# A change to a kernel

A Trainium2 kernel in raw Bass. Each change is traced through the code before it is run; then its result is given, and at the end why.

## The inputs

From the reference program:

~~~python
D_MODEL = 1024
BATCH = 1
SEQ = 256
DEPTH = 2
HEAD_DIM = 64
H_A = 8
KV_RANK = 128
H_IDX = 8
D_IDX = 64
TOPK_MAX = 256
H_B = 8
Q_BLOCK = 128
N_BUCKETS = 32
T5_MAX_DIST = 128
G_C = 8
CHUNK = 128
C_WIDTH = G_C * HEAD_DIM
G_D = 8
D_WIDTH = G_D * HEAD_DIM
CONV_W = 3
D_FF = 2816
N_EVEN = (DEPTH + 1) // 2
N_ODD = DEPTH // 2
ALPHA = (2.0 * DEPTH) ** 0.25
BETA = (8.0 * DEPTH) ** -0.25
LN_EPS = 1e-5
EVEN_WIDTHS = (H_A * HEAD_DIM, KV_RANK, H_IDX * D_IDX, D_IDX, H_IDX,
               H_B * HEAD_DIM, H_B * HEAD_DIM, H_B * HEAD_DIM, H_B)
ODD_WIDTHS = (C_WIDTH, C_WIDTH, D_WIDTH, D_WIDTH, D_WIDTH)
EVEN_PROJ = sum(EVEN_WIDTHS)
ODD_PROJ = sum(ODD_WIDTHS)
EVEN_MIX = H_A * HEAD_DIM + H_B * HEAD_DIM
ODD_MIX = C_WIDTH + D_WIDTH
F32 = jnp.float32
N_MIXERS = 4
GRID_W = 64
MEM_LEN = 256
NORM_EPS = 1e-6
ATT_HEADS = 16
ATT_KV_HEADS = 4
ATT_HEAD_DIM = D_MODEL // ATT_HEADS
ATT_Q_W = ATT_HEADS * ATT_HEAD_DIM
ATT_KV_W = ATT_KV_HEADS * ATT_HEAD_DIM
WINDOW = 128
def setup_inputs(seed=0):
    out = dict(first_inputs(seed))
    for name, value in second_inputs(seed + 1).items():
        if name != "x":
            out[name + "_2"] = value
    return out
def setup_inputs(seed=0):
    import zlib
    import numpy as np
    out = dict(_drawn_inputs(seed))
    spreads = {}
    factors = {'od_sgu_g': 25.086,
     'a_sink_2': 8.0,
     'b_lb_logits_2': 8.0,
     'ffn_conv_b_2': 3.322,
     'od_sgu_b': 2.695}
    for name, (base, spread) in spreads.items():
        noise = np.random.default_rng([zlib.crc32(name.encode()), seed]).standard_normal(out[name].shape)
        drawn = base * np.exp(spread * noise) if base else spread * noise
        out[name] = jnp.asarray(drawn.astype(out[name].dtype))
    for name, factor in factors.items():
        out[name] = (out[name] * factor).astype(out[name].dtype)
    return out
~~~

## The kernel

This version passes the check below. Parts that the changes do not touch are left out, as marked.

~~~python
from contextlib import ExitStack
import numpy as np
import concourse.bass as bass
from concourse import mybir
F32 = mybir.dt.float32
F32R = mybir.dt.float32r
BF16 = mybir.dt.bfloat16
I32 = mybir.dt.int32
ALU = mybir.AluOpType
ACT = mybir.ActivationFunctionType
AX = mybir.AxisListType
ALPHA = 4.0 ** 0.25
# ... lines 13 to 19 left out
def schedule():
    s, first, fills = [], {}, []
    def add(name, n, w=2048, at=0, ends=None, key=None):
# ... lines 23 to 26 left out
        up, down = ("up1", "down1") if kind == 1 else ("up2", "down2")
# ... lines 28 to 41 left out
    fill(("mem_k", 0))
    ffn(0, 1, 0)
    fill(("mem_k", 1))
# ... lines 45 to 49 left out
    fill(("mem_v", 1), ("mem_k", 2))
# ... lines 51 to 55 left out
    fill(("mem_k", 3))
# ... lines 57 to 61 left out
    add("hg_t", 16)
# ... lines 63 to 68 left out
SCHED, FIRST, FILL = schedule()
NTILE = len(SCHED)
SPLIT = [m for m in range(NTILE) if SCHED[m][0][:3] != "mem"]
PLACE = {m: i for i, m in enumerate(SPLIT)}
DONE = [0] * NTILE
_n = 0
for _m in range(NTILE):
    _n += SCHED[_m][3]
    DONE[_m] = _n
for _m in range(NTILE - 2, -1, -1):
    if SCHED[_m][3] == 0:
        DONE[_m] = DONE[_m + 1]
def ffn_up(k, j):
    return FIRST["ffn", k] + (j if j < 2 else 3 * (j // 2) - 1 + j % 2 if j < 20 else j + 8)
def ffn_down(k, d):
# ... lines 84 to 93 stand in the diff
NEXT = [l + len(f) + 1 for l, f in zip(LAST, FILL)]
MS0 = {"even": 0, 0: 8, "odd": 30, 1: 38, "window": 60, 2: 72, "hgrn": 94, 3: 106}
CC = {}
_n = 0
for _name, _w in (("ident", 128), ("cmf", 128), ("tril", 128), ("m64", 256), ("ones", 256), ("m1", 512),
# ... lines 99 to 102 left out
PC = {}
# ... lines 104 to 111 left out
        self.sem, self.n = sem, 0
    def up(self):
        self.n += 1
        return self.sem
# ... lines 116 to 120 left out
        self.at += n
        assert self.at <= ARENA, self.at
        return self.ar[:, a:a + n]
# ... lines 124 to 131 stand in the diff
        def sem(name):
            return ctx.enter_context(nc.semaphore("s_" + name))
        def mark(name):
# ... lines 135 to 153 left out
        bank = [ctx.enter_context(nc.psum_tensor(f"ps{i}", [128, 512], F32)) for i in range(8)]
# ... lines 155 to 158 left out
        gb2 = gb[:, :, :].rearrange("p a d -> p (a d)")
# ... lines 160 to 168 left out
        ident = C("ident")
# ... lines 170 to 173 left out
        d_skw, d_bh, d_wk, d_wv = sem("d_skw"), sem("d_bh"), sem("d_wk"), sem("d_wv")
# ... lines 175 to 178 left out
        w_hi, w_lo_p, w_lo_v, w_done = sem("w_hi"), sem("w_lo_p"), sem("w_lo_v"), sem("w_done")
        dv, aa, pp = mark("dv"), mark("aa"), mark("pp")
# ... lines 181 to 187 left out
        xh, xs0, xs1, xr, sq = mark("xh"), mark("xs0"), mark("xs1"), mark("xr"), mark("sq")
# ... lines 189 to 192 left out
        def load(m):
            name, i, w, _ = SCHED[m]
            o = m - NRAW
# ... lines 196 to 205 stand in the diff
                return
            sp.dma_start(raw[m % NRAW][:, 0:w], T[name][i]).then_inc(w_land[m % NRAW], 16)
        def landed(engine, m):
            engine.wait_ge(w_land[m % NRAW], 16 * (m // NRAW + 1))
        def parts_of(m):
            return whi[PLACE[m] % NSPLIT], wlo[PLACE[m] % NSPLIT]
        def high_part(m):
            if m in PLACE:
                p, w = PLACE[m], SCHED[m][2]
                if m == 0:
                    ac.wait_ge(d_w0, 16)
                    ac.activation(whi[0][:, 0:1024], raw[0][:, 0:1024], ACT.Copy).then_inc(w_hi0)
                    landed(ac, 0)
                    ac.activation(whi[0][:, 1024:2048], raw[0][:, 1024:2048], ACT.Copy).then_inc(w_hi)
                    return
                landed(ac, m)
                if p >= NSPLIT:
                    ac.wait_ge(w_done, DONE[SPLIT[p - NSPLIT]])
                ac.activation(parts_of(m)[0][:, 0:w], raw[m % NRAW][:, 0:w], ACT.Copy).then_inc(w_hi)
        def low_part_pool(m):
# ... lines 226 to 237 stand in the diff
                    ve.wait_ge(w_hi0, 1)
                    ve.tensor_tensor(lo[:, a], r[:, a], hi[:, a].bitcast(F32), ALU.subtract).then_inc(w_lo0)
                    ve.wait_ge(w_hi, 1)
# ... lines 241 to 247 stand in the diff
                high_part(ahead["act"])
                ahead["act"] += 1
        def pool_weights(m):
# ... lines 251 to 253 left out
        def dve_weights(m):
            while ahead["dve"] <= min(m, NTILE - 1):
                low_part_dve(ahead["dve"])
                ahead["dve"] += 1
        def sp_weights(m):
            while ahead["sp"] <= min(m, NTILE - 1):
                load(ahead["sp"])
                ahead["sp"] += 1
# ... lines 262 to 268 stand in the diff
            S = XS if S is None else S
            if m == 0:
                pe.wait_ge(w_lo0, 1)
                hi, lo = parts_of(0)
            else:
                hi, lo = weights(m)
            for i in range(SCHED[m][2] // 1024):
# ... lines 276 to 278 left out
                for k in range(8):
                    if ready and i == 0:
                        ready(k)
                    c = slice(1024 * i + 128 * k, 1024 * i + 128 * k + 128)
                    pe.matmul(d, hi[:, c], S[:, k, 0:256], start=(k == 0), stop=False)
                    pe.matmul(d, hi[:, c], S[:, k, 256:512], start=False, stop=False)
                    last = pe.matmul(d, lo[:, c], S[:, k, 0:256], start=False, stop=(k == 7))
            last.then_inc(w_done)
        def accumulate(tiles, S, ks, n, accs, ready, first, last):
            per = 2048 // n
            c = min(n, 512)
            times = SCHED[tiles[-1]][3]
            got = [(i,) + parts_of(m) for i, m in enumerate(tiles)]
            seen = -1
            whole = list(range((n + 511) // 512))
            for tt in range(2):
                if times < 4:
                    parts = [(got, whole)]
                elif tt == 0:
# ... lines 298 to 300 left out
                for some, hs in parts:
                    for i, hi, lo in some:
# ... lines 303 to 305 left out
                        for j in range(per):
# ... lines 307 to 312 left out
                            for p, (x, w) in enumerate(((sh, hi), (sh, lo), (sl, hi))):
                                for h in hs:
                                    ins = pe.matmul(accs[tt][h][:, 0:c], x, w[:, n * j + c * h:n * j + c * h + c],
                                                    start=(begin and p == 0), stop=(end and p == 2))
                    if times == 4 and len(hs) == 1:
                        ins.then_inc(w_done)
                if times == 2 or (times == 1 and tt == 1):
                    ins.then_inc(w_done)
# ... lines 321 to 335 left out
        def no_wait(k, tt=0):
            return None
        def ms_high(chunk, src):
            ac.activation(MS[:, chunk, 0:256], src, ACT.Copy).then_inc(ms_hi.up())
        def ms_low(chunk, src):
            ve.wait_ge(ms_hi.sem, ms_lo.n + 1)
            ve.tensor_tensor(MS[:, chunk, 256:512], src, MS[:, chunk, 0:256].bitcast(F32),
                             ALU.subtract).then_inc(ms_lo.up())
        def root_dve(dst, src, scale, eps):
            ve.wait_ge(dv.sem, dv.n)
            ve.tensor_scalar(dst, src, scale, eps, ALU.mult, ALU.add).then_inc(nv.up())
        def root_ready():
            ve.wait_ge(nr.sem, nv.n)
        def root_pool(dst):
            po.wait_ge(nv.sem, nr.n + 1)
            po.tensor_tensor(dst, dst, mhalf, ALU.pow).then_inc(nr.up())
        def newton(dst, src, scale, eps, between=lambda: None):
            n = src.shape[1]
            a, b, y = nw[:, 0:n], nw[:, 16:16 + n], dst
            ve.tensor_scalar(a, src, scale, eps, ALU.mult, ALU.add).then_inc(dv.up())
# ... lines 356 to 373 left out
        def acc_done(n, tt, h):
            return DONE[LAST[n]] - 3 + 2 * tt + h
        def xr_at(n, tt, h):
            return 4 * n + 2 * tt + h + 1
        def half_rows(h):
            return slice(512 * h, 512 * h + 512)
        def turn_bank(tt, q):
            return bank[4 + q if tt == 0 else 2 + q]
        def norm_pe(n):
            if n == 0:
                pe.transpose(bank[7][0:32, 0:128], pc[:, PC["rg"][0]:PC["rg"][1]], ident).then_inc(g_tp.up())
            rows = xn if n < 3 else yb
            for tt in range(2):
                for f, i, j in CUTS[n][tt]:
                    fill_pe(n, f, i, j)
                for q in range(2):
                    o = turn_bank(tt, q)
                    if n < 3:
                        pe.wait_ge(xr.sem, xr_at(n, tt, q))
                    else:
                        pe.wait_ge(ly.sem, 4 * (n - 3) + 2 * tt + q + 1)
                    for i in range(4):
                        k = 4 * q + i
                        last = pe.transpose(o[:, 128 * i:128 * i + 128], rows[:, tt, 128 * k:128 * k + 128], ident)
                    last.then_inc(tp.up())
            for f, i, j in CUTS[n][2]:
# ... lines 400 to 402 left out
        def fill_pe(n, f, first, end):
            m = FILL[n][f]
            name, i = SCHED[m][0], SCHED[m][1]
            w = raw[m % NRAW]
            if first == 0:
                landed(pe, m)
            for x in range(first, end):
                if name == "mem_k":
                    b, k = x // 8, x % 8
                    last = pe.matmul(key_bank(n)[:, 256 * b:256 * b + 256], w[:, 1024 * b + 128 * k:1024 * b + 128 * k + 128],
                                     MEM[:, k, :], start=(k == 0), stop=(k == 7))
# ... lines 414 to 419 left out
            if end == (16 if name == "mem_k" else 8):
                last.then_inc(w_done)
        def fill_act(n):
            for f, m in enumerate(FILL[n]):
                name, i = SCHED[m][0], SCHED[m][1]
                if name == "mem_k":
                    ac.wait_ge(w_done, DONE[m])
                    ac.activation(MK[i // 2][:, 512 * (i % 2):512 * (i % 2) + 512], key_bank(n)[:, :], ACT.Copy).then_inc(f_out.up())
                elif i in (0, 3):
                    ac.wait_ge(w_done, DONE[m])
                    for tt in range(2):
                        ac.activation(MV[i // 2][:, 512 * tt:512 * tt + 512], bank[6 + tt][:, :], ACT.Copy).then_inc(f_out.up())
        def fill_dve(n):
            if n == 3:
                ve.wait_ge(w_done, DONE[FILL[n][0]])
                for tt in range(2):
                    c = slice(512 * tt, 512 * tt + 512)
# ... lines 437 to 445 left out
        def xs_act(n, tt):
            for q in range(2):
                hi, lo, bv = xs_views(tt, q)
                ac.wait_ge(tp.sem, 4 * n + 2 * tt + q + 1)
                ac.activation(hi, bv, ACT.Copy).then_inc(xh.up())
        def xs_dve(n, tt):
            for q in range(2):
                hi, lo, bv = xs_views(tt, q)
                ve.wait_ge(xh.sem, 4 * n + 2 * tt + q + 1)
                ve.tensor_tensor(lo, bv, hi.bitcast(F32), ALU.subtract).then_inc((xs1 if tt else xs0).up())
        def layer_norm_dve(n, tt):
            o = 32 * tt
            for h in range(2):
                c = half_rows(h)
                ve.wait_ge(w_done, acc_done(n, tt, h))
                if n == 0:
                    ve.wait_ge(d_x[tt], 16)
                else:
                    ve.wait_ge(xr.sem, xr_at(n - 1, tt, h))
# ... lines 465 to 477 left out
            for h in range(2):
                c = half_rows(h)
                ve.wait_ge(dv.sem, dv.n - 1 + h)
                ve.scalar_tensor_tensor(xn[:, tt, c], yb[:, tt, c], st[:, o + 14:o + 15], gb[:, 1, c], ALU.mult,
                                        ALU.add).then_inc(xr.up())
# ... lines 483 to 496 left out
        def residual_dve(n, tt):
# ... lines 498 to 507 left out
            for h in range(2):
                c = half_rows(h)
                ve.wait_ge(xr.sem, xr_at(n - 1, tt, h))
                ve.scalar_tensor_tensor(xn[:, tt, c], yb[:, tt, c], st[:, 32 * tt + 25:32 * tt + 26], xn[:, tt, c],
                                        ALU.mult, ALU.add).then_inc(xr.up())
        def gained_dve(n, tt):
# ... lines 514 to 516 left out
            for h in range(2):
                c = half_rows(h)
                ve.wait_ge(xr.sem, xr_at(n, tt, h))
# ... lines 520 to 543 left out
        def norm_act(n):
            def of_acc(tt):
                squares_act(tt, lambda h: accs[tt][h][:, :], 22, [(w_done, acc_done(n, tt, h)) for h in range(2)])
            def of_x(tt):
                squares_act(tt, lambda h: xn[:, tt, half_rows(h)], 16, [(xr.sem, xr_at(n, tt, h)) for h in range(2)])
            if n == 0:
                ac.wait_ge(g_tp.sem, 1)
                ac.activation(gp[0:32, 0:128], bank[7][0:32, 0:128], ACT.Copy).then_inc(g_cp.up())
# ... lines 552 to 580 left out
        def gains_sp(n):
# ... lines 582 to 585 left out
            else:
                sp.wait_ge(xr.sem, xr_at(n - 1, 1, 1))
# ... lines 588 to 631 left out
        def prelude_act():
            for tt in range(2):
                for q in range(2):
                    hi, lo, bv = x_views(tt, q)
                    ac.wait_ge(x_tp.sem, 2 * tt + q + 1)
                    ac.activation(hi, bv, ACT.Copy).then_inc(x_hi.up())
            act_weights(1)
        def mem_act():
            ac.wait_ge(d_pc, 16)
            for k in range(8):
                ac.wait_ge(m_tp.sem, k // 2 + 1)
                ac.activation(MEM[:, k, :], bank[k // 2][:, 256 * (k % 2):256 * (k % 2) + 256], ACT.Copy,
                              scale=col("memg", k)).then_inc(m_ev.up())
# ... lines 645 to 648 left out
        def prelude_dve():
            ve.memset(mhalf, -0.5).then_inc(half.up())
            for tt in range(2):
                for q in range(2):
                    hi, lo, bv = x_views(tt, q)
                    ve.wait_ge(x_hi.sem, 2 * tt + q + 1)
                    ve.tensor_tensor(lo, bv, hi.bitcast(F32), ALU.subtract).then_inc(x_lo.up())
# ... lines 656 to 665 left out
        def prelude_sp():
# ... lines 667 to 679 left out
            sp.dma_start(skew.rearrange("h (p n) -> p h n", n=384), rb.rearrange("p (h n) -> p h n", h=8)).then_inc(d_skw, 16)
# ... lines 681 to 684 left out
        def turn_pe(h, base, t, P, pairs):
# ... lines 686 to 689 left out
            for a, b in pairs:
                last = pe.transpose(t[h % 2][:, b:b + 128], p[:, a:a + 128], ident)
# ... lines 692 to 694 left out
        def top_dve(h, base, s, NM, segs, sink=None):
            nm = NM[h % 4]
            ve.wait_ge(a_sc.sem, base + h + 1)
            if sink is None and segs[0] == (0, 128):
                for i, (a, b) in enumerate(segs):
                    ins = ve.tensor_reduce(nm[:, i:i + 1], s[h % 2][:, a:b], AX.X, ALU.max, negate=True)
                ins.then_inc(a_mx.up())
                return
            ins = ve.tensor_reduce(nm[:, 0:2], s[h % 2][:, :].rearrange("p (t s) -> p t s", t=2), AX.X, ALU.max, negate=True)
            if sink is not None:
                ins.then_inc(dv.up())
                ve.wait_ge(dv.sem, dv.n)
                ins = ve.tensor_scalar(nm[:, 0:2], nm[:, 0:2], sink[1], None, ALU.min)
            ins.then_inc(a_mx.up())
        def soft_act(h, base, s, P, NM, segs, sink=None):
# ... lines 710 to 713 left out
            for i, (a, b) in enumerate(segs):
                ins = ac.activation(p[:, a:b], s[h % 2][:, a:b], ACT.Exp, bias=nm[:, i:i + 1], accum_out=nm[:, 2 + i:3 + i])
            if sink is not None:
                ins = ac.activation(nm[:, 6:8], nm[:, 0:2], ACT.Exp, bias=sink[0])
            ins.then_inc(a_ex.up())
        def normal_dve(h, base, P, NM, segs, sink=None):
# ... lines 720 to 726 left out
            for i, (a, b) in enumerate(segs):
                ins = ve.tensor_scalar(p[:, a:b], p[:, a:b], nm[:, 4 + i:5 + i], None, ALU.mult)
            ins.then_inc(a_nm.up())
        def copy_act(h, base, t, PT, n):
            if h % 2 == 0:
# ... lines 732 to 734 left out
                ac.activation(PT[0][:, 0:n], t[0][:, 0:n], ACT.Copy).then_inc(a_pt[0].up())
        def copy_dve(h, base, t, PT, n):
            if h % 2:
                ve.wait_ge(a_tn.sem, base + h + 1)
                if h >= 2:
                    ve.wait_ge(a_va.sem, base + h - 1)
# ... lines 741 to 751 stand in the diff
        RR = [R(384) for _ in range(2)]
        eP = [S] + [R(384) for _ in range(2)] + [RR[0]]
        WI, M8 = R(32), R(16)
        MB = R(192).bitcast(BF16)
# ... lines 756 to 763 stand in the diff
        esegs = [(0, 128), (128, 384)]
        epairs = [(0, 0), (128, 128), (256, 256)]
        eS, eT, ePAIR = [bank[0], bank[1]], [bank[2], bank[3]], [bank[4], bank[5]]
        ea, ev_, eb, ec, eo = FIRST["ev_a"], FIRST["ev_v"], FIRST["ev_b"], FIRST["ev_c"], FIRST["ev_o"]
# ... lines 768 to 774 left out
        def even_pe():
            project(ea, bank[4], x_ready)
# ... lines 777 to 779 left out
            project(ea + 1, bank[5])
            bias_rows_pe(range(4, 8))
            project(ea + 2, bank[6])
            mem_pe()
            pe.wait_ge(e_ac.sem, 1)
            pe.wait_ge(x_lo.sem, 4)
            for tt in range(2):
                ins = pe.transpose(bank[7][:, 16 * tt:16 * tt + 16], FW[0:16, 128 * tt:128 * tt + 128], ident[0:16, 0:16])
            ins.then_inc(e_fw.up())
            for h in range(8):
                pe.wait_ge(e_ac.sem, 3 + h // 4)
# ... lines 791 to 794 left out
                q = slice(64 * (h % 2), 64 * (h % 2) + 64)
                for tt in range(2):
                    a, b = esegs[tt]
                    c = 256 * (h // 2) + 128 * tt
                    ins = pe.matmul(bank[h % 4][:, a:b], QI[q, c:c + 128], KI[q, 0:b - a], start=True, stop=True)
                ins.then_inc(e_ix.up())
            project(ea + 3, bank[4])
            project(ea + 4, bank[5])
            project(ea + 5, bank[6])
            pe.wait_ge(e_wi.sem, 1)
            project(ea + 6, bank[7])
            pe.wait_ge(e_re.sem, 8)
            acc = [[bank[0]], [bank[1]]]
            accumulate([ev_], XS, [0, 1, 2, 3], 512, acc, no_wait, True, False)
# ... lines 809 to 815 stand in the diff
                    if i == 0:
                        pe.wait_ge(e_ac.sem, 13)
                    if i == 1:
                        pe.wait_ge(e_ac.sem, 14)
# ... lines 820 to 827 left out
                if i == 0:
                    pe.wait_ge(e_ac.sem, 12)
                    project(eb + 1, bank[7])
                if i == 3:
                    pe.wait_ge(e_ac.sem, 17)
                    project(ec, bank[7])
                    pe.wait_ge(e_ac.sem, AT_CT)
                    for tt in range(2):
                        ins = pe.transpose(bank[6][:, 128 * tt:128 * tt + 128], CT[:, 128 * tt:128 * tt + 128], ident)
                    ins.then_inc(e_ct.up())
                if 0 <= i - 6 < 8:
# ... lines 839 to 852 stand in the diff
            if p == 0:
                pe.wait_ge(e_ac.sem, 16)
            if p >= 2:
                pe.wait_ge(ms_lo.sem, E0 + p - 1)
        def value_b(h):
            if h % 2 == 0:
                pair_free(h // 2)
            pe.wait_ge(e_ac.sem, AT_VB)
            o = ePAIR[h // 2 % 2]
            q = slice(64 * (h % 2), 64 * (h % 2) + 64)
            v = slice(64 * h, 64 * h + 64)
            pt = ePT[h % 2]
            pe.matmul(o[q, 0:256], VB[:, v], pt[:, 0:256], start=True, stop=False)
            pe.matmul(o[q, 128:256], VB[:, 512 + 64 * h:576 + 64 * h], pt[:, 256:384], start=False,
                      stop=True).then_inc(a_va.up())
        def latent_query(h):
            q = slice(64 * (h % 2), 64 * (h % 2) + 64)
            c = 256 * (h // 2)
            pe.wait_ge(e_ac.sem, AT_QA[h // 2] if h else 18)
# ... lines 872 to 877 left out
        def score_a(o, h):
# ... lines 879 to 883 left out
            for tt in range(2):
                a, b = esegs[tt]
                pe.matmul(o[:, a:b], ql[:, 128 * tt:128 * tt + 128], CT[:, 0:b - a], start=True, stop=False)
                pe.matmul(o[:, a:b], ident, Bh[:, 256 * h + 128 - 128 * tt:256 * h + 256], start=False, stop=False)
# ... lines 888 to 897 left out
        def post_a(h):
# ... lines 899 to 904 left out
            q = slice(64 * (h % 2), 64 * (h % 2) + 64)
            pe.matmul(ePAIR[p % 2][q, 0:256], WV[:, 64 * h:64 * h + 64], OA[h % 2], start=True, stop=True).then_inc(e_po.up())
        def even_act():
            def out_of(m, i, dst, scale=1.0):
# ... lines 909 to 914 stand in the diff
            for tt in range(2):
                ac.wait_ge(d_mem[tt], 16)
                ac.activation(yb[:, tt, :], gb[:, tt, :], ACT.Square, accum_out=st[:, 20 + tt:21 + tt]).then_inc(m_sq.up())
            for j in range(2):
                act_weights(ea + 3 + j)
                if j:
                    mem_act()
                ac.wait_ge(w_done, DONE[ea + 1 + j])
                ac.activation(QI[:, 512 * j:512 * j + 512], bank[5 + j][:, :], ACT.Copy, scale=0.125).then_inc(e_ac.up())
# ... lines 924 to 928 left out
            act_weights(ea + 5)
            z = slice(0, 104)
# ... lines 931 to 933 left out
            ac.activation(FW[z, :], FZ[z, :], ACT.Abs).then_inc(e_ab.up())
            ac.wait_ge(e_ab.sem, 1)
            ac.activation(FW[z, :], FW[z, :], ACT.Exp, scale=-1.0).then_inc(aa.up())
# ... lines 937 to 954 stand in the diff
                    copy_act(i - 3, 0, eT, ePT, 384)
                if 0 <= i - 4 < 8 and i % 2:
# ... lines 957 to 963 left out
                if i == 0:
                    act_weights(eb + 3)
                if i == 1:
                    ac.wait_ge(w_done, DONE[eb + 1])
                    ac.activation(QA[:, 256:768], bank[7][:, :], ACT.Copy).then_inc(e_ac.up())
                if i == 3:
                    act_weights(ec + 2)
                if i == 4:
                    out_of(ec, 0, QA[:, 768:1024])
                if 0 <= i - 6 < 8:
# ... lines 974 to 977 left out
                    ac.activation(QL[h % 3], bank[7][:, 0:256], ACT.Copy, scale=0.125).then_inc(e_ql.up())
                if 0 <= i < 16:
                    soft_act(i, 0, eS, eP, eNM, esegs)
# ... lines 981 to 992 stand in the diff
            for h in range(8):
                r = RR[h % 2]
# ... lines 995 to 1017 left out
            z = slice(0, 104)
            ve.wait_ge(e_ac.sem, 1)
            ve.tensor_scalar(FZ[z, :], FW[z, :], col("bf", 0, 104), None, ALU.add).then_inc(e_fz.up())
            ve.wait_ge(e_ab.sem, 1)
            ve.tensor_scalar(FZ[z, :], FZ[z, :], 0.0, None, ALU.min).then_inc(dv.up())
            ve.wait_ge(dv.sem, dv.n)
            ve.wait_ge(e_ln.sem, 1)
            ve.tensor_tensor(FZ[z, :], FZ[z, :], FW[z, :], ALU.subtract).then_inc(dv.up())
# ... lines 1026 to 1039 stand in the diff
            ve.wait_ge(dv.sem, dv.n)
            ve.tensor_scalar(MB[:, 128:256], S[:, 128:256], NEG, None, ALU.add).then_inc(e_mb.up())
            for a in (0, 256):
# ... lines 1043 to 1065 left out
            dve_weights(NEXT[0])
        def even_pool():
            pool_weights(NEXT[0])
        def even_sp():
            sp_weights(ea + 6)
            sp.wait_ge(d_skw, 16)
# ... lines 1072 to 1078 left out
        R = Arena(ar)
# ... lines 1080 to 1103 left out
        def ffn_act(k):
            act_weights(ffn_up(k, 1) + 1)
            for j in range(22):
# ... lines 1107 to 1109 left out
                ac.wait_ge(w_done, DONE[t])
                if j >= 4:
                    ac.wait_ge(f_mu.sem, 22 * k + j - 3)
                if k < 2:
                    for a in range(2):
                        ins = ac.activation(g[:, 256 * a:256 * a + 256], o[:, 256 * a:256 * a + 256], ACT.Copy, scale=w[a][2])
                    ins.then_inc(f_in.up())
# ... lines 1117 to 1167 left out
        R = Arena(ar)
# ... lines 1169 to 1175 left out
        U = R(1024)
# ... lines 1177 to 1179 left out
        OX = [R(256) for _ in range(2)]
# ... lines 1181 to 1215 left out
        def odd_act():
            act_weights(ov + 3)
            for tt in range(2):
                ac.wait_ge(w_done, DONE[ov + 1] - 1 + tt)
                ac.activation(VG[:, 512 * tt:512 * tt + 512], bank[tt][:, :], ACT.Gelu_apprx_tanh).then_inc(o_vg.up())
            for j in range(2):
                act_weights(ot + j + 2)
                ac.wait_ge(w_done, DONE[ot + j])
# ... lines 1224 to 1227 left out
            ac.activation(WH, SW, ACT.Copy).then_inc(o_wh.up())
            for i in range(4):
                act_weights(ot + i + 4)
                if i == 1:
                    ac.wait_ge(o_vn.sem, 1)
                    ac.activation(XH, XC, ACT.Copy).then_inc(o_xh.up())
                ac.wait_ge(w_done, DONE[ot + 2 + i])
                if i >= 2:
                    ac.wait_ge(o_z.sem, i - 1)
                ac.activation(GC[i % 2], bank[[6, 7, 4, 5][i]][:, 0:256], ACT.Copy).then_inc(o_gc.up())
# ... lines 1238 to 1248 left out
        def odd_dve():
            ve.wait_ge(d_sw, 16)
            ve.tensor_tensor(SW.rearrange("p (g t) -> p g t", g=8), SW.rearrange("p (g t) -> p g t", g=8),
                             C("tril").unsqueeze(1).to_broadcast([128, 8, 128]), ALU.mult).then_inc(o_sw.up())
            for zb in ZB:
                ins = ve.memset(zb[:, 0:2], 0.0)
            ins.then_inc(dv.up())
# ... lines 1256 to 1263 left out
            ve.tensor_tensor(v3, v3, S1.unsqueeze(2).to_broadcast([128, 16, 64]), ALU.subtract).then_inc(o_sq.up())
# ... lines 1265 to 1269 left out
            ve.tensor_tensor(x3, v3, S3.unsqueeze(2).to_broadcast([128, 16, 64]), ALU.mult).then_inc(dv.up())
            ve.wait_ge(dv.sem, dv.n)
            ve.wait_ge(d_gn, 16)
            ve.tensor_tensor(XC.rearrange("p (t d) -> p t d", t=2), XC.rearrange("p (t d) -> p t d", t=2),
                             GN.unsqueeze(1).to_broadcast([128, 2, 512]), ALU.mult).then_inc(o_vn.up())
            dve_weights(ot + 4)
            ve.wait_ge(o_wh.sem, 1)
            ve.tensor_tensor(WL, SW, WH.bitcast(F32), ALU.subtract).then_inc(o_wl.up())
            for i in range(4):
                if i < 3:
                    dve_weights(ot + 5 + i)
                if i == 1:
                    ve.wait_ge(o_xh.sem, 1)
                    ve.tensor_tensor(XL, XC, XH.bitcast(F32), ALU.subtract).then_inc(o_wl.up())
# ... lines 1284 to 1294 left out
            for c in range(4):
                ve.wait_ge(o_mx.sem, c + 1)
                ve.wait_ge(o_u.sem, 2)
                for r in range(2):
                    p = slice(64 * r, 64 * r + 64)
                    v = lambda ap: ap.rearrange("p (a t) -> p a t", a=2)
                    ins = ve.tensor_tensor(v(OX[c % 2][p, :]), v(U[p, 256 * c:256 * c + 256]),
# ... lines 1302 to 1348 left out
        def cross_query_act(X, j):
            ac.wait_ge(w_done, DONE[X.m0 + j])
            ac.activation(X.XQ[:, 512 * j:512 * j + 512], X.pbank[j][:, :], ACT.Copy,
                          scale=float(np.float32(128 ** -0.5))).then_inc(X.xq.up())
        R = Arena(ar)
        KR, QR, VN = R(512), R(2048), R(512)
# ... lines 1355 to 1363 left out
        QS = MS[:, 0:8, :].rearrange("p c (r t) -> p c r t", r=2)
        KD = MS[:, 8:10, :].rearrange("p c (r t) -> p c r t", r=2)
        KL = MS[:, 10:12, :].rearrange("p c (r t) -> p c r t", r=2)
# ... lines 1367 to 1440 left out
        def rope_dve(i):
            v2 = lambda ap: ap.rearrange("p (a n) -> p a n", a=2)
            bc = lambda name: C(name).unsqueeze(1).to_broadcast([128, 2, 256])
            dst = KR if i == 0 else QR[:, 512 * i - 512:512 * i]
# ... lines 1445 to 1452 left out
        def split_act(i):
            ac.wait_ge(r_out.sem, i + 1)
            for r in range(2):
                if i == 0:
                    src = KR[head_rows(r), :].rearrange("p (j t) -> p j t", j=2)
                    ac.activation(KD[head_rows(1 - r), :, r, :], src, ACT.Copy)
                    ins = ac.activation(KD[head_rows(r), :, r, :], src, ACT.Copy)
                else:
                    src = QR[head_rows(r), 512 * i - 512:512 * i].rearrange("p (c t) -> p c t", c=2)
                    ins = ac.activation(QS[head_rows(r), 2 * i - 2:2 * i, r, :], src, ACT.Copy)
            ins.then_inc(r_qh.up())
        def split_dve(i):
            ve.wait_ge(r_qh.sem, i + 1)
            for r in range(2):
                if i == 0:
                    src = KR[head_rows(r), :].rearrange("p (j t) -> p j t", j=2)
                    ve.memset(KL[head_rows(1 - r), :, r, :].bitcast(F32), 0.0)
                    ins = ve.tensor_tensor(KL[head_rows(r), :, r, :], src, KD[head_rows(r), :, r, :].bitcast(F32), ALU.subtract)
                else:
                    src = QR[head_rows(r), 512 * i - 512:512 * i].rearrange("p (c t) -> p c t", c=2)
                    ins = ve.tensor_tensor(QS[head_rows(1 - r), 2 * i - 2:2 * i, r, :], src,
# ... lines 1474 to 1543 left out
        R = Arena(ar)
        HV = yb
        SZ, SQ = R(512), R(512)
# ... lines 1547 to 1580 left out
        def at_q(h):
            return ht + 2 * h + 1
# ... lines 1583 to 1682 left out
        def hgrn_act():
# ... lines 1684 to 1698 left out
            for tt in range(2):
                for h in range(2):
                    ac.wait_ge(w_done, DONE[hw + 2] - 1 + tt)
                    ac.activation(HV[:, tt, 512 * h:512 * h + 512], accs[tt][h][:, :], ACT.Copy).then_inc(h_vn.up())
# ... lines 1703 to 1705 left out
            for n in range(11):
                if 0 <= n - 1 < 8:
# ... lines 1708 to 1712 left out
                    for d in range(2):
                        o = 8 * d + h
                        ins = ac.activation(lf[:, d, 1:257], SZ[:, 256 * d:256 * d + 256], ACT.Ln, bias=lm[:, o:o + 1],
                                            scale=e0[:, o:o + 1])
                    ins.then_inc(h_lf.up())
                if n:
                    act_weights(min(at_z(n + 1), LAST[6]))
                if 0 <= n - 1 < 8:
# ... lines 1721 to 1724 left out
                    ac.activation(NN, DD, ACT.Exp, scale=-1.0).then_inc(h_de.up())
# ... lines 1726 to 1728 left out
                if n < 8:
                    ac.wait_ge(w_done, DONE[at_z(n)])
# ... lines 1731 to 1735 left out
                    ac.activation(SN[n % 2], BZ[n % 2][:, :], ACT.Sigmoid, scale=-1.0).then_inc(h_sz.up())
# ... lines 1737 to 1748 left out
                if n < 8:
                    ac.wait_ge(w_done, DONE[at_q(n)])
# ... lines 1751 to 1757 left out
        def root_act(h):
# ... lines 1759 to 1761 left out
            ac.activation(RS, HSUM[:, 0:256], ACT.Ln, bias=EPS, scale=1.0 / 128).then_inc(aa.up())
            ac.wait_ge(aa.sem, aa.n)
            ac.activation(RS, RS, ACT.Exp, scale=-0.5).then_inc(h_rs.up())
# ... lines 1765 to 1769 left out
        def hgrn_dve():
# ... lines 1771 to 1780 left out
            ve.tensor_tensor(e0, l0, lm, ALU.subtract).then_inc(l_e.up())
            ve.tensor_tensor(e1, l1, lm, ALU.subtract).then_inc(l_e.up())
# ... lines 1783 to 1792 left out
            ve.tensor_tensor(lm, lm, e0, ALU.subtract).then_inc(dv.up())
            ve.wait_ge(dv.sem, dv.n)
            ve.tensor_scalar(e0, lm, -1.0, 1.0, ALU.mult, ALU.add).then_inc(l_e.up())
            dve_weights(hw + 1)
            top_dve(0, HB, xS, hNM, csegs)
            top_dve(1, HB, xS, hNM, csegs)
            dve_weights(hw + 2)
# ... lines 1800 to 1804 left out
            dve_weights(at_z(0))
            normal_dve(2, HB, hP, hNM, csegs)
            normal_dve(3, HB, hP, hNM, csegs)
            cross_split_dve(0)
# ... lines 1809 to 1814 stand in the diff
                if n - 1 < 8:
                    gates_dve(n - 1)
# ... lines 1817 to 1820 left out
                dve_weights(min(at_z(n + 1), LAST[6]))
# ... lines 1822 to 1831 left out
                    ve.scalar_tensor_tensor(UG[h % 2], HVAL[:, 0:256], col("bng", h), GT[h % 2], ALU.mult,
                                            ALU.mult).then_inc(h_ug.up())
# ... lines 1834 to 1839 stand in the diff
            if h >= 2:
                ve.wait_ge(h_ug.sem, h - 1)
            ve.tensor_tensor(QQ[h % 2], SQ[:, 0:256], BQ[h % 2][:, 0:256], ALU.mult).then_inc(dv.up())
            ve.tensor_tensor(GT[h % 2], SQ[:, 256:512], BQ[h % 2][:, 256:512], ALU.mult).then_inc(h_gt.up())
        def differences_dve(h):
# ... lines 1845 to 1857 left out
            ve.tensor_tensor(v(DD), v(CS), mid, ALU.subtract)
            m4 = MM.rearrange("p (b j) -> p b j", j=4)
            n4 = AA[:, 16:32].rearrange("p (b j) -> p b j", j=4)
            ve.tensor_tensor(n4[:, :, 0:2], m4[:, :, 1:2].to_broadcast([128, 4, 2]), m4[:, :, 0:2], ALU.subtract)
            ve.tensor_tensor(n4[:, :, 2:4], m4[:, :, 2:4], m4[:, :, 1:2].to_broadcast([128, 4, 2]), ALU.subtract)
            m8 = MM.rearrange("p (d j) -> p d j", j=8)
            ve.tensor_tensor(to_far[:, :, 0:4], m8[:, :, 3:4].to_broadcast([128, 2, 4]), m8[:, :, 0:4], ALU.subtract)
            ve.tensor_tensor(to_far[:, :, 4:8], m8[:, :, 4:8], m8[:, :, 3:4].to_broadcast([128, 2, 4]), ALU.subtract).then_inc(h_di.up())
        def masked_dve(h):
# ... lines 1867 to 1873 left out
            for i in range(4):
# ... lines 1875 to 1877 left out
                ins = ve.tensor_tensor(ap, ap, uv, ALU.add)
            ins.then_inc(h_mk.up())
        def factors_dve(h):
# ... lines 1881 to 1892 left out
            def scaled(dst, src, g, n, a, b):
# ... lines 1894 to 1988 left out
        def sync_program():
# ... lines 1990 to 1998 left out
            for tt in range(2):
                sp.wait_ge(xr.sem, xr_at(7, tt, 1))
# ... lines 2001 to 2007 left out
def constants():
# ... lines 2009 to 2011 left out
    def put(name, a):
        lo, hi = CC[name]
# ... lines 2014 to 2022 left out
    for tile in range(2):
        for s in range(128):
            b = s // 32
            lo = 128 * tile + 32 * b
# ... lines 2027 to 2049 left out
def layouts(d):
# ... lines 2051 to 2059 left out
    def span(lo, n=1):
# ... lines 2061 to 2063 left out
    r["mem_k"] = np.concatenate([tiles(mk[l], span(0, 4)) for l in range(2)])
# ... lines 2065 to 2104 left out
    r["hg_t"] = tiles(w, [c for h in range(8) for c in (
        span(2048 + 128 * h)[0], span(3072 + 128 * h)[0], span(128 * h)[0], span(4096 + 128 * h)[0])])
# ... lines 2107 to 2113 left out
    def put(name, v):
        lo, hi = PC[name]
# ... lines 2116 to 2145 left out
~~~

## The check

Each version is built for the chip and then run in the instruction-level simulator with its race detector on. The run must end, and the outputs must be finite and agree with the reference within bounds. A version can fail by a data race, a semaphore race, a deadlock, NaN or inf, wrong values, a read of memory that it has not written, or a refusal by the build. The simulator fills memory that was never written with NaN and refuses most reads of bytes that still belong to an earlier tile. The race detector takes semaphore waits and drains, with what follows from them, as order. Queue order serves between TensorE's matmuls and transposes, except in the row-tile case below; on another engine it does not order a compute instruction's write after an earlier compute instruction's read, whatever the distance. It also counts as data races, when nothing orders them, two engines on one PSUM bank and 32-partition quadrant, reads included; two matmuls from different row tiles of one tiling mode into one bank and quadrant; and two Pool instructions in which different Q7 cores both read or both write the same 16 partitions, the cores being counted from each operand's start partition. A wait on an engine's compute instruction covers its earlier compute instructions. Most reads of SBUF or PSUM bytes last written under another tensor's name are refused, padding included.

## Change 1, to the kernel above

~~~diff
--- before.py
+++ after.py
@@ -84,10 +84,10 @@
     return FIRST["ffn", k] + (3 * d + 4 if d < 8 else 22 + d)
 LAST = [FIRST["ev_o"] + 3, ffn_down(0, 10), FIRST["od_o"] + 3, ffn_down(1, 10),
         FIRST["wa_o"] + 5, ffn_down(2, 10), FIRST["hg_p"] + 3, ffn_down(3, 10)]
-CUTS = [[[(0, 0, 8)], [(0, 8, 9)], [(0, 9, 16)]],
+CUTS = [[[(0, 0, 8)], [(0, 8, 13)], [(0, 13, 16)]],
         [[(0, 0, 8)], [(0, 8, 16)], []],
-        [[(0, 0, 4)], [(0, 4, 5)], [(0, 5, 8)]],
-        [[(0, 0, 8)], [(1, 0, 5)], [(1, 5, 16)]],
+        [[(0, 0, 4)], [(0, 4, 6)], [(0, 6, 8)]],
+        [[(0, 0, 8), (1, 0, 6)], [(1, 6, 12)], [(1, 12, 16)]],
         [[(0, 0, 8)], [(0, 8, 13)], [(0, 13, 16)]],
         [[(0, 0, 8)], [(1, 0, 8)], []],
         [[], [], []]]
@@ -124,8 +124,9 @@
 POOLT = [_t[0] in ("ev_v", "ev_b", "ev_c", "ev_o", "hg_x") or (_t[0][:2] == "wa" and _t[0] != "wa_k")
          or (_t[0] == "ev_a" and _t[1] > 1) or (_t[0] == "hg_t" and _t[1] % 2 == 1)
          or (_t[0] == "hg_o" and _t[1] % 2 == 1) for _t in SCHED]
+SHARED = [_t[0] == "hg_t" and _t[1] % 2 == 1 for _t in SCHED]
 LOP = np.cumsum([_p and _m in PLACE for _m, _p in enumerate(POOLT)]).tolist()
-LOV = np.cumsum([not _p and _m in PLACE for _m, _p in enumerate(POOLT)]).tolist()
+LOV = np.cumsum([(not _p or SHARED[_m]) and _m in PLACE for _m, _p in enumerate(POOLT)]).tolist()
 def program(nc, T, out):
     with ExitStack() as ctx:
         pe, ve, ac, po, sp = nc.tensor, nc.vector, nc.scalar, nc.gpsimd, nc.sync
@@ -196,10 +197,11 @@
             if o >= 0:
                 if o not in PLACE:
                     sp.wait_ge(w_done, DONE[o])
-                elif POOLT[o]:
-                    sp.wait_ge(w_lo_p, LOP[o])
                 else:
-                    sp.wait_ge(w_lo_v, LOV[o])
+                    if POOLT[o]:
+                        sp.wait_ge(w_lo_p, LOP[o])
+                    if not POOLT[o] or SHARED[o]:
+                        sp.wait_ge(w_lo_v, LOV[o])
             if m == 0:
                 sp.dma_start(raw[0][:, 0:1024], T[name][i][:, 0:1024]).then_inc(d_w0, 16)
                 sp.dma_start(raw[0][:, 1024:2048], T[name][i][:, 1024:2048]).then_inc(w_land[0], 16)
@@ -226,12 +228,12 @@
             if m in PLACE and POOLT[m]:
                 r, (hi, lo), w = raw[m % NRAW], parts_of(m), SCHED[m][2]
                 po.wait_ge(w_hi, PLACE[m] + 1)
-                for a in range(0, w, 512):
+                for a in range(0, w // 2 if SHARED[m] else w, 512):
                     c = slice(a, a + 512)
                     ins = po.tensor_tensor(lo[:, c], r[:, c], hi[:, c].bitcast(F32), ALU.subtract)
                 ins.then_inc(w_lo_p)
         def low_part_dve(m):
-            if m in PLACE and not POOLT[m]:
+            if m in PLACE and (not POOLT[m] or SHARED[m]):
                 r, (hi, lo), w = raw[m % NRAW], parts_of(m), SCHED[m][2]
                 if m == 0:
                     a, b = slice(0, 1024), slice(1024, 2048)
@@ -241,7 +243,8 @@
                     ve.tensor_tensor(lo[:, b], r[:, b], hi[:, b].bitcast(F32), ALU.subtract).then_inc(w_lo_v)
                     return
                 ve.wait_ge(w_hi, PLACE[m] + 1)
-                ve.tensor_tensor(lo[:, 0:w], r[:, 0:w], hi[:, 0:w].bitcast(F32), ALU.subtract).then_inc(w_lo_v)
+                c = slice(w // 2 if SHARED[m] else 0, w)
+                ve.tensor_tensor(lo[:, c], r[:, c], hi[:, c].bitcast(F32), ALU.subtract).then_inc(w_lo_v)
         ahead = {"act": 0, "pool": 0, "dve": 0, "sp": 0}
         def act_weights(m):
             while ahead["act"] <= min(m, NTILE - 1):
@@ -262,7 +265,7 @@
         def weights(m):
             if POOLT[m]:
                 pe.wait_ge(w_lo_p, LOP[m])
-            else:
+            if not POOLT[m] or SHARED[m]:
                 pe.wait_ge(w_lo_v, LOV[m])
             return parts_of(m)
         def project(m, o, ready=None, S=None):
@@ -741,11 +744,11 @@
                 ve.tensor_copy(PT[1][:, 0:n], t[1][:, 0:n]).then_inc(a_pt[1].up())
         R = Arena(ar)
         Bh = R(2048)
-        L = R(256)
+        R(256)
         OA = [R(256) for _ in range(2)]
         FW, FZ = OA
         CT = R(256)
-        QI, KI, QB, KB, VB = R(1024), R(256), R(1024), R(1024), R(1024)
+        QI, KI, QX, VB = R(1024), R(256), R(2048), R(1024)
         WK, WV = R(512), R(512)
         QA, CN = QI, KI
         S = R(384)
@@ -756,8 +759,8 @@
         eNM = [R(8) for _ in range(4)]
         QL = [R(256) for _ in range(2)] + [RR[1][:, 0:256]]
         ePT = [R(384) for _ in range(2)]
-        RH = gb2
-        rv = RH.rearrange("p (h t) -> p h t", h=8)
+        KX = gb2
+        hx4 = lambda ap, r: ap.rearrange("p (c r t) -> p c r t", r=2, t=256)[:, :, r, :]
         e_ac, e_wi, e_ix, e_re, e_fw = mark("e_ac"), mark("e_wi"), mark("e_ix"), mark("e_re"), mark("e_fw")
         e_fz, e_ab, e_ln, e_cum, e_mb = mark("e_fz"), mark("e_ab"), mark("e_ln"), mark("e_cum"), mark("e_mb")
         e_cn, e_ct, e_qp, e_ql, e_oa, e_po = (mark("e_" + k) for k in ("cn", "ct", "qp", "ql", "oa", "po"))
@@ -809,7 +812,7 @@
             accumulate([ev_ + 1], XS, [4, 5, 6, 7], 512, acc, no_wait, False, True)
             pe.wait_ge(e_ac.sem, 6)
             project(eb, bank[4])
-            pe.wait_ge(e_cum.sem, 6)
+            pe.wait_ge(e_cum.sem, 8)
             pe.wait_ge(cb_in.sem, 1)
             for i in range(-2, 22):
                 if 0 <= i < 16:
@@ -839,14 +842,11 @@
                     latent_query(i - 6)
             output(eo, 8, ms_ready(E0, lambda k: (k + 4) % 8))
         def score_b(o, h):
-            q = slice(64 * (h % 2), 64 * (h % 2) + 64)
-            g = slice(64 * (h % 2), 64 * (h % 2) + 40)
-            c = 256 * (h // 2)
+            c = 256 * h
             pe.wait_ge(e_ac.sem, max(AT_QB[h // 2], AT_KB[h // 2]))
             for tt in range(2):
                 a, b = esegs[tt]
-                pe.matmul(o[:, a:b], QB[q, c + 128 * tt:c + 128 * tt + 128], KB[q, c:c + b - a], start=True, stop=False)
-                pe.matmul(o[:, a:b], L[g, 128 * tt:128 * tt + 128], rv[g, h, 0:b - a], start=False, stop=False)
+                pe.matmul(o[:, a:b], QX[:, c + 128 * tt:c + 128 * tt + 128], KX[:, c:c + b - a], start=True, stop=False)
                 last = pe.matmul(o[:, b - 128:b], identb, cmb, start=False, stop=True)
             return last
         def pair_free(p):
@@ -909,6 +909,14 @@
                 ac.wait_ge(w_done, DONE[m])
                 b = bank[4 + [0, 1, 2, 0, 1, 2, 3, 0, 0, 0, 3, 3][m - ea]]
                 ac.activation(dst, b[:, 256 * i:256 * i + 256], ACT.Copy, scale=scale).then_inc(e_ac.up())
+            def heads_of(m, i, dst, c, scale=1.0):
+                ac.wait_ge(w_done, DONE[m])
+                b = bank[4 + [0, 1, 2, 0, 1, 2, 3, 0, 0, 0, 3, 3][m - ea]]
+                for r in range(2):
+                    p = slice(64 * r, 64 * r + 64)
+                    ins = ac.activation(dst[p, 512 * c + 256 * r:512 * c + 256 * r + 256], b[p, 256 * i:256 * i + 256], ACT.Copy,
+                                        scale=scale)
+                ins.then_inc(e_ac.up())
             act_weights(ea + 2)
             out_of(ea, 0, FW)
             out_of(ea, 1, KI)
@@ -937,18 +945,18 @@
             ac.wait_ge(aa.sem, aa.n)
             ac.activation(FW[z, :], FW[z, :], ACT.Ln, bias=1.0).then_inc(e_ln.up())
             out_of(ea + 3, 0, CT)
-            out_of(ea + 3, 1, QB[:, 0:256], 0.125)
             ac.wait_ge(d_skw, 16)
+            heads_of(ea + 3, 1, QX, 0, 0.125)
             for j in range(3):
                 act_weights(ea + 6 + j)
-                out_of(ea + 4 + j, 0, KB[:, 256 * j:256 * j + 256])
-                out_of(ea + 4 + j, 1, QB[:, 256 * j + 256:256 * j + 512], 0.125)
+                heads_of(ea + 4 + j, 0, KX, j)
+                heads_of(ea + 4 + j, 1, QX, j + 1, 0.125)
             act_weights(ev_ + 3)
             for tt in range(2):
                 ac.wait_ge(w_done, DONE[ev_ + 1] - 1 + tt)
                 ac.activation(VB[:, 512 * tt:512 * tt + 512], bank[tt][:, :], ACT.Copy).then_inc(e_ac.up())
             act_weights(eb + 2)
-            out_of(eb, 0, KB[:, 768:1024])
+            heads_of(eb, 0, KX, 3)
             out_of(eb, 1, QA[:, 0:256])
             for i in range(-2, 22):
                 if 0 <= i - 3 < 16:
@@ -981,12 +989,9 @@
             act_weights(NEXT[0])
         e_sc = mark("e_sc")
         def even_dve():
-            ve.memset(L, 0.0).then_inc(dv.up())
-            ve.wait_ge(dv.sem, dv.n)
-            ve.memset(L[32:40, :], 1.0)
-            ve.memset(L[96:104, :], 1.0)
             ve.wait_ge(m_tp.sem, 4)
-            ve.memset(RH, 0.0).then_inc(dv.up())
+            for r in range(2):
+                ve.memset(hx4(KX, r)[64 - 64 * r:128 - 64 * r], 0.0).then_inc(dv.up())
             ve.wait_ge(e_fw.sem, 1)
             ve.tensor_scalar(WI, bank[7][:, 0:32], float(np.float32(8 ** -0.5)), None, ALU.mult).then_inc(e_wi.up())
             ve.wait_ge(e_wi.sem, 1)
@@ -1026,14 +1031,20 @@
             ve.wait_ge(dv.sem, dv.n)
             ve.tensor_tensor_scan(FW[z, :], C("ones", 104), FZ[z, :], 0.0, ALU.mult, ALU.add).then_inc(dv.up())
             ve.wait_ge(dv.sem, dv.n)
-            for a in (0, 64):
+            ve.wait_ge(d_skw, 16)
+            for r in range(2):
+                ve.memset(hx4(QX, r)[64 - 64 * r:128 - 64 * r], 0.0).then_inc(dv.up())
+            ve.tensor_scalar(FZ[z, :], FW[z, :], -1.0, None, ALU.mult).then_inc(dv.up())
+            ve.wait_ge(dv.sem, dv.n)
+            for r in range(2):
+                a = 64 - 64 * r
                 b = a + 32
-                ve.tensor_copy(L[a:a + 8, :], FW[a:a + 8, :]).then_inc(e_cum.up())
-                ve.tensor_copy(rv[a:a + 8], ident[a:a + 8, a:a + 8].unsqueeze(2).to_broadcast([8, 8, 256])).then_inc(e_cum.up())
-                ve.tensor_scalar(FZ[b:b + 8, :], FW[b:b + 8, :], -1.0, None, ALU.mult).then_inc(dv.up())
-                ve.wait_ge(dv.sem, dv.n)
-                ve.tensor_tensor(rv[b:b + 8], ident[b:b + 8, b:b + 8].unsqueeze(2).to_broadcast([8, 8, 256]),
-                                 FZ[b:b + 8, :].unsqueeze(1).to_broadcast([8, 8, 256]), ALU.mult).then_inc(e_cum.up())
+                own = lambda p: ident[p:p + 8, p:p + 8].rearrange("p (c r) -> p c r", r=2)[:, :, r:r + 1].to_broadcast([8, 4, 256])
+                row = lambda ap: ap.unsqueeze(1).to_broadcast([8, 4, 256])
+                ve.tensor_copy(hx4(QX, r)[a:a + 8], row(FW[a:a + 8, :])).then_inc(e_cum.up())
+                ve.memset(hx4(QX, r)[b:b + 8], 1.0).then_inc(e_cum.up())
+                ve.tensor_copy(hx4(KX, r)[a:a + 8], own(a)).then_inc(e_cum.up())
+                ve.tensor_tensor(hx4(KX, r)[b:b + 8], own(b), row(FZ[b:b + 8, :]), ALU.mult).then_inc(e_cum.up())
             select(16)
             ve.wait_ge(dv.sem, dv.n)
             ve.tensor_scalar(S, S, -2e38, 1e30, ALU.is_lt, ALU.mult).then_inc(dv.up())
@@ -1809,6 +1820,7 @@
             cross_split_dve(1)
             dve_weights(at_z(1))
             copy_dve(3, HB, xT, hPT, 512)
+            dve_weights(at_q(1))
             cross_split_dve(2)
             cross_split_dve(3)
             for n in range(1, 11):
@@ -1834,6 +1846,7 @@
                 if 0 <= n - 3 < 8:
                     ve.wait_ge(h_on.sem, n - 2)
                     ms_low(n - 3, ON[(n - 3) % 2])
+                dve_weights(min(at_q(n + 1), LAST[6]))
             dve_weights(NEXT[6])
         def gates_dve(h):
             ve.wait_ge(h_sq.sem, h + 1)
~~~

### Trace

1. Diff, in order.
- `CUTS`: fill cut points move in rows 0, 2 and 3. Row 3 also moves part of fill 1 from the tt=1 place to the tt=0 place.
- `SHARED`, `LOV`: odd hg_t tiles count for both w_lo_p and w_lo_v.
- `load`: SP waits on both semaphores for such tiles.
- `low_part_pool`/`low_part_dve`: Pool takes the first half of lo, DVE the second.
- `weights`: PE waits on both.
- Arena: L becomes an unnamed hole, QB and KB become QX (2048), and KX is gb2.
- `e_cum` wait goes from 6 to 8.
- `score_b`: one 128-row matmul replaces two.
- `heads_of`: new ACT copies into QX and KX.
- `even_dve`: new memsets and bias rows.
- hgrn DVE: new `dve_weights(at_q(..))` calls.

2. CUTS rows 0 and 2. Row 0 covers 0-8, 8-13, 13-16, a total of 16 for mem_k. Row 2 covers 0-4, 4-6, 6-8, a total of 8. Each fill stays whole and in order, `first == 0` still occurs once, and the end value still reaches `last.then_inc(w_done)`. The first piece keeps its place. Only the sizes of the pieces before and after the second half's transposes change, so these close.

3. CUTS row 3. The printed fill calls give FILL[0]=mem_k 0, FILL[1]=mem_k 1, and `fill(("mem_v", 1), ("mem_k", 2))`; row 3 is the row with fills 0 and 1 of lengths 8 and 16, and `if n == 3: ve.wait_ge(w_done, DONE[FILL[n][0]])` handles mem_v 1. The counts are 0-8 for fill 0 and 0-6, 6-12, 12-16 for fill 1, so they are complete. What changes is when the first mem_k matmul runs.
In norm_pe, tt=0, `for f, i, j in CUTS[n][tt]: fill_pe(...)` runs before `pe.wait_ge(xr.sem, xr_at(n, tt, q))` (or the ly wait for n >= 3). Before the change, mem_k began at tt=1, after PE had passed the tt=0 waits for q=0 and q=1. For n=3 those waits are `ly.sem >= 1` and `>= 2`. Now mem_k steps 0-5 run ahead of them, and the mem_k branch shows only `landed(pe, m)`.

4. Which bank does `key_bank(3)` name? Its body is left out, so each bank is tested.
- mem_v fills go to `bank[6 + tt]` by fill_act for i in (0, 3). For mem_v 1, two 512-column halves are read by DVE in fill_dve, whose bank lines are left out. Two banks must hold it until DVE has read them.
- The transposes use `turn_bank`: banks 4 and 5 for tt=0, banks 2 and 3 for tt=1.
- The norm reads `accs[tt][h][:, :]`, four full 512-column banks. In norms 0 to 2 the tt=0 transposes into 4 and 5 run without any wait for tt=1's accumulators, and the other fills run into 6 and 7 before any wait. The four accumulators therefore likely lie in banks 0 to 3.
So at the head of norm 3 all eight banks are taken: 0-3 accumulators not yet read, 4-5 about to receive transposes, 6-7 mem_v. mem_k 2 fills a whole bank (`key_bank(n)[:, 256 * b:256 * b + 256]`, b in 0, 1).

5. Could it be 6 or 7? mem_k would then overwrite mem_v 1 with no PE wait on DVE's read. Could it be 4 or 5? In the passing code mem_k at tt=1 would overwrite transposes that ACT and DVE still read through `xs_views`, with no wait for that in the printed loop. Could it be 2 or 3? The tt=1 transposes land there between mem_k pieces. The consistent choice is 0 or 1, the accumulators of tt=0. They are free once the tt=0 ly marks show their readers finished, and that is where the passing version put mem_k.

6. Order of the early access. PE finishes acc[0], increments w_done, and DVE and ACT wait on `acc_done(3, 0, h)` before they read. PE goes on: mem_v 1 steps 0-7, then mem_k step 0 with start=True into bank 0 or 1. Does anything make PE wait for those reads? `landed` waits for SP's DMA, which waits on a slot's earlier use (`w_done`, w_lo_p or w_lo_v of tile m - NRAW). That is weight-splitting work, not the residual's reading of the accumulator. No printed wait closes it. The reader and the PE write share a bank and all quadrants. The Trainium skill's PSUM page says two engines on the same bank and quadrant collide, and that the chip does not arbitrate. A write after an unordered read is a race whatever the timing.

7. Shared tiles. The width halves: with w=2048 Pool takes chunks 0 and 512 and DVE takes 1024-2047, so nothing overlaps and one increment goes to each semaphore. LOP and LOV are cumulative in tile order, each engine's `ahead` runs in tile order, and SP and PE wait on both. DVE waits `w_hi`, whose producer waits w_done for the reused slot, so lo is not overwritten early. The new calls to at_q(1) and at_q(n + 1) add DVE waits on ACT's high parts. ACT's matching calls in hgrn are partly left out, so a cycle is not shown.

8. Bias rows. For r=0, a=64 and b=96: rows 64-71 of QX get the cumulative sums, rows 96-103 get 1, KX rows 64-71 select the head, and rows 96-103 get the negated sums. r=1 uses 0 and 32. Four marks per r make 8, which matches the wait. The memsets zero the other rows of each head first, but are the later writes ordered after them? QX's memsets and FZ precede `ve.wait_ge(dv.sem, dv.n)`, and KX's memsets are older still, so they are. heads_of writes the opposite 64 partitions. The shapes [8, 4, 256] agree.

9. Arena. L's 256 stays as a hole and QB+KB (2048) becomes QX, so the total is unchanged. The skew staging is guarded by `d_skw` on ACT and DVE. KX's reuse of gb follows `m_tp` on DVE, and on ACT through mem_act. ACT's own Square read of gb precedes its wait on aa.sem, which covers it. The e_ac count is kept, one per call.

10. Weighing. The attention and shared-tile parts hold on the printed lines. The row 3 cut starts mem_k 2 before PE has waited for the tt=0 accumulator readers, while every bank is occupied. The unseen key_bank body leaves slight doubt. The forecast is an unordered PSUM access between PE and the norm's reader; wrong values would rank behind it.

Verdict before the run: it fails with a data race (chance of passing: 12 in 100).

### Result

The version failed with a data race.

~~~text
PsumBankConflict: PSUM bank conflict (core 0): PE WRITE(ps0) and the earlier DVE READ(ps0) both use PSUM bank 0, partitions 0-31, and nothing orders them: the earlier instruction is DVE instruction #686 and engine PE is only synchronized with DVE instructions through #685.
Prior Instruction I-13553 : DVE TensorScalarPtr wait:S[s_xr]>=9 out=[dt.float32@yb_set:[[2048, 128], [1, 512]]] in=[dt.float32@xn_set:[[2048, 128], [1, 512]], 1.4142135623730951, dt.float32@ps0_set:[[512, 128], [1, 512]]] op0=AluOpType.mult reverse0=False op1=AluOpType.add reverse1=False apply_transpose=False is_tensor_scalar_addr=False is_scalar_tensor_tensor=True is_tensor_tensor_scan=False negate_second_output=False  update:S[s_dv]++1
Current Instruction I-4651 :  PE Matmult wait:S[s_w_land1]>=544 out=[dt.float32@ps0_set:[[512, 128], [1, 256]]] in=[dt.float32@ar_set+12222:[[14270, 128], [1, 256]], dt.float32@raw1_set:[[2048, 128], [1, 128]]] start_tensor_calc=True stop_tensor_calc=False tile_size=(128, 128) tile_position=(0, 0) 
~~~

## Trying a fix

Step 6 found this fault. The PE matmul that waits on `w_land1` opens `mem_k` in `ps0`, while DVE #686, waiting `s_xr` >= 9 = `xr_at(2, 0, 0)`, reads `ps0` for norm 3. The `(1, 0, 6)` piece must follow the tt=0 `ly.sem` waits again.

~~~diff
--- before.py
+++ after.py
@@ -88,5 +88,5 @@
         [[(0, 0, 8)], [(0, 8, 16)], []],
         [[(0, 0, 4)], [(0, 4, 6)], [(0, 6, 8)]],
-        [[(0, 0, 8), (1, 0, 6)], [(1, 6, 12)], [(1, 12, 16)]],
+        [[(0, 0, 8)], [(1, 0, 12)], [(1, 12, 16)]],
         [[(0, 0, 8)], [(0, 8, 13)], [(0, 13, 16)]],
         [[(0, 0, 8)], [(1, 0, 8)], []],
~~~

At the tt=1 place PE has already waited for `ly.sem` through 2, as in the passing version, so the reads of `ps0` are ordered before all twelve steps. The steps stay whole and in order, with one final `w_done`, and 12 still run before the tt=1 transposes. The remaining risk lies later: the DVE halves of shared `hg_t` tiles and the new `at_q` calls may meet a left-out ACT wait and deadlock. That is the smaller weight. Chance of passing: 80 in 100.

The patched version passed the check.

The run confirms a cure in the simulator; the patched version was not run on a chip. PE again passes norm 3's tt=0 waits before `mem_k` starts. The first try's "must follow the tt=0 `ly.sem` waits again" is too strong: a PE wait for the reader ahead of the piece is another place to mend. That `ly.sem` covers the read rests on left-out lines. The patch gives up the six-step head start.

## Why change 1 failed

The deciding rule comes from the check and the message: two engines on one PSUM bank and quadrant must be ordered. Before the change, PE's tt=0 waits stood ahead of the first write. The Trainium skill's PSUM page adds that the chip does not arbitrate. There an overlap raises an error and can spoil the read, and a matmul that ran before the read would replace the sum in the columns it writes, here the first 256 of the bank.

The trace in hindsight. Steps 3 to 6 decided it: the moved piece, the elimination that leaves bank 0 or 1, and the missing wait. The result fixes the bank as 0 and the reader as DVE.

Steps 4 and 5 rested on the left-out body of `key_bank`, and step 5 also on left-out lines for who raises `ly`. Step 6 names "DVE and ACT" as readers. The message shows only DVE, and whether ACT reads the accumulator in norm 3 is in left-out lines. Step 6 also calls all of a slot's earlier use weight-splitting work. For a tile outside `PLACE`, `load` waits for `w_done`, which is PE's own use of the slot. That does not cover the norm's reader either.

Step 7 left a wait cycle open. The patched version changes only row 3 of `CUTS` and passes, so the simulator found no deadlock there. The same pass leaves the bias rows of step 8 and the `gb` reuse of step 9 without a reported fault.

To carry over. When filler matmuls are moved earlier in a PE stream, list the waits they no longer stand behind, and check that the waits that remain, with what follows from them, still order PE after every other engine's earlier access to the bank and quadrants the filler writes. A wait for the filler's own weights to land need not do so.
